# A change to a kernel

A Trainium2 kernel in Tile for eight cores. Each change is traced through the code before it is run; then its result is given, and at the end why.

## The inputs

From the reference program:

~~~python
D_MODEL = 1024
BATCH = 1
SEQ = 512
DEPTH = 2
D_FF = 2816
EPS = 1e-6
FOURIER_GROUPS = 8
FOURIER_GROUP_DIM = 128
FOURIER_WIDTH = FOURIER_GROUPS * FOURIER_GROUP_DIM
DIL_PAIRS = ((128, 1), (512, 4), (2048, 16))
DIL_HEADS_PER_GROUP = 2
DIL_HEAD_DIM = 64
DIL_HEADS = DIL_HEADS_PER_GROUP * len(DIL_PAIRS)
DIL_WIDTH = DIL_HEADS * DIL_HEAD_DIM
DIL_OUT_WIDTH = DIL_HEADS_PER_GROUP * DIL_HEAD_DIM
DIFF_HEADS = 4
DIFF_HEAD_DIM = 64
DIFF_QK_WIDTH = DIFF_HEADS * 2 * DIFF_HEAD_DIM
DIFF_V_DIM = 2 * DIFF_HEAD_DIM
DIFF_V_WIDTH = DIFF_HEADS * DIFF_V_DIM
SUBLN_EPS = 1e-5
Q_BLOCK = 128
IN_WIDTH = FOURIER_WIDTH + 3 * DIL_WIDTH + 2 * DIFF_QK_WIDTH + DIFF_V_WIDTH
N_BRANCHES = 3
NUM_BUCKETS = 32
MAX_DISTANCE = 1024
N_BIAS_HEADS = DIL_HEADS + DIFF_HEADS
NEG_INF = -1e30
kernel_name = "hybrid_gated_fourier_dilated_diff_encoder"
_drawn_inputs = setup_float32
def setup_float32(seed: int = 0) -> dict:
    key = jax.random.key(0)
    ks = jax.random.split(key, 26)
    def nrm(k, shape, fan_in):
        return jax.random.normal(k, shape, jnp.float32) * (fan_in ** -0.5)
    def gain(k, shape):
        return 1.0 + 0.05 * jax.random.normal(k, shape, jnp.float32)
    L = DEPTH
    return {
        "x": jax.random.normal(ks[0], (BATCH, SEQ, D_MODEL), jnp.float32),
        "g_ffn1": gain(ks[1], (L, D_MODEL)),
        "w_ffn1_gate": nrm(ks[2], (L, D_MODEL, D_FF), D_MODEL),
        "w_ffn1_up": nrm(ks[3], (L, D_MODEL, D_FF), D_MODEL),
        "w_ffn1_down": nrm(ks[4], (L, D_FF, D_MODEL), D_FF),
        "g_mix": gain(ks[5], (L, D_MODEL)),
        "w_in": nrm(ks[6], (L, D_MODEL, IN_WIDTH), D_MODEL),
        "w_gate": nrm(ks[7], (L, D_MODEL, N_BRANCHES * D_MODEL), D_MODEL),
        "b_gate": 0.02 * jax.random.normal(ks[8], (L, N_BRANCHES * D_MODEL), jnp.float32),
        "w_br_a": nrm(ks[9], (L, FOURIER_WIDTH, D_MODEL), FOURIER_WIDTH),
        "w_br_b": nrm(ks[10], (L, DIL_OUT_WIDTH, D_MODEL), DIL_OUT_WIDTH),
        "w_br_c": nrm(ks[11], (L, DIFF_V_WIDTH, D_MODEL), DIFF_V_WIDTH),
        "w_out": nrm(ks[12], (L, D_MODEL, D_MODEL), D_MODEL),
        "lam_q1": 0.1 * jax.random.normal(ks[13], (L, DIFF_HEAD_DIM), jnp.float32),
        "lam_k1": 0.1 * jax.random.normal(ks[14], (L, DIFF_HEAD_DIM), jnp.float32),
        "lam_q2": 0.1 * jax.random.normal(ks[15], (L, DIFF_HEAD_DIM), jnp.float32),
        "lam_k2": 0.1 * jax.random.normal(ks[16], (L, DIFF_HEAD_DIM), jnp.float32),
        "subln_g": gain(ks[17], (L, DIFF_V_DIM)),
        "rel_bias": 0.5 * jax.random.normal(ks[18], (NUM_BUCKETS, N_BIAS_HEADS), jnp.float32),
        "g_ffn2": gain(ks[19], (L, D_MODEL)),
        "w_ffn2_gate": nrm(ks[20], (L, D_MODEL, D_FF), D_MODEL),
        "w_ffn2_up": nrm(ks[21], (L, D_MODEL, D_FF), D_MODEL),
        "w_ffn2_down": nrm(ks[22], (L, D_FF, D_MODEL), D_FF),
        "g_final": gain(ks[23], (D_MODEL,)),
    }
def setup_float32(seed=0):
    import zlib
    import numpy as np
    out = dict(_drawn_inputs(seed))
    spreads = {}
    factors = {'b_gate': 8.0, 'lam_q1': 3.32, 'lam_k1': 2.879, 'lam_q2': 3.246, 'lam_k2': 3.84}
    for name, (base, spread) in spreads.items():
        noise = np.random.default_rng([zlib.crc32(name.encode()), seed]).standard_normal(out[name].shape)
        drawn = base * np.exp(spread * noise) if base else spread * noise
        out[name] = __import__('jax').numpy.asarray(drawn.astype(out[name].dtype))
    for name, factor in factors.items():
        out[name] = (out[name] * factor).astype(out[name].dtype)
    return out
def setup_inputs():
    return {k: jnp.asarray(v).astype(jnp.bfloat16) for k, v in setup_float32(0).items()}
~~~

## The kernel

This version passes the check below. Parts that the changes do not touch are left out, as marked.

~~~python
import math
import numpy as np
import ml_dtypes
import concourse.bass as bass
from concourse import mybir
BF = mybir.dt.bfloat16
F32 = mybir.dt.float32
ACT = mybir.ActivationFunctionType
ALU = mybir.AluOpType
AX = mybir.AxisListType
GROUPS = [list(range(8))]
ALLC = ("core_a", "core_b", "hbm")
S, D, DFF, L = 512, 1024, 2816, 2
FL = DFF // 8
NH = 2
TW = 32
NEG = -1e30
LEAD = 2.0
WARM = {(1, 1, 0): 12, (4, 1, 0): 12, (5, 1, 0): 4, (5, 1, 16): 6}
SPLIT = {"1": (1, 1), "2": (0, 1), "4": (1, 1), "5": (0, 1)}
WARM0 = 20
FFN_PRIO = {"silu": (8,), "ffn": (4, 1, 9, 0), "yp": (9,), "order": (3, 3, 1, 0), "start": (8, 7, 3, 6, 1)}
ORDERS = [
# ... lines 24 to 28 left out
PRIO = [
# ... lines 30 to 41 left out
def input_shard_spec():
    return {
        "w_ffn1_gate": (None, None, ALLC),
        "w_ffn1_up": (None, None, ALLC),
        "w_ffn1_down": (None, ALLC, None),
        "w_ffn2_gate": (None, None, ALLC),
        "w_ffn2_up": (None, None, ALLC),
        "w_ffn2_down": (None, ALLC, None),
        "w_out": (None, ALLC, None),
    }
class Sched:
    LAT = {"PE": 0.2, "ACT": 0.2, "DVE": 0.14, "POOL": 0.0, "DMA": 0.7, "LD": 2.0, "ST": 1.0}
    def __init__(self):
        self.free = {e: 0.0 for e in self.LAT}
        self.tasks, self.ev, self.n = [], {}, 0
        self.slots = {"g": [0.0] * 8}
        self.cur = None
        self.t = 0.0
    def spawn(self, gen, prio, at=0.0):
        t = {"k": (prio, self.n), "gen": gen, "ready": at, "pend": at, "op": None, "ev": None, "same": None}
        self.n += 1
        self.tasks.append(t)
        self.advance(t)
    def rel(self, pool):
        t = self.cur
        self.slots[pool].append(max(t["ready"], t["pend"]))
    def advance(self, t):
        while True:
# ... lines 70 to 72 left out
            except StopIteration:
                self.tasks.remove(t)
                return
            if r[0] == "ev":
                if r[1] not in self.ev:
                    t["ev"], t["op"] = r[1], None
                    return
                t["ready"] = max(t["ready"], self.ev[r[1]])
            elif r[0] in ("set", "post"):
                self.ev[r[1]] = max(t["ready"], t["pend"])
                if r[0] == "set":
                    t["ready"] = self.ev[r[1]]
                    t["same"] = None
                for o in list(self.tasks):
                    if o["ev"] == r[1]:
                        o["ev"] = None
                        o["ready"] = max(o["ready"], self.ev[r[1]])
                        self.advance(o)
                self.cur = t
# ... lines 92 to 96 left out
            else:
                t["op"] = r
                return
    def start(self, t):
        e = t["op"][0]
        ready = t["ready"]
        if e == "PE" and t["same"] == "PE":
            ready -= self.LAT["PE"]
        s = max(ready, self.free["DMA" if e == "LD" else e])
        for f in t["op"][2:]:
            if f in self.slots:
                if not self.slots[f]:
                    return None
                s = max(s, min(self.slots[f]))
        return s
    def run(self):
        while self.tasks:
            best, key = None, None
            for t in self.tasks:
                if t["op"] is None:
                    continue
                s = self.start(t)
                if s is not None and (key is None or (round(s, 2), t["k"]) < key):
                    best, key = t, (round(s, 2), t["k"])
            t, s = best, self.start(best)
            e, dur, flags = t["op"][0], t["op"][1], t["op"][2:]
            for f in flags:
                if f in self.slots:
                    self.slots[f].remove(min(self.slots[f]))
            self.t = s
            self.free["DMA" if e == "LD" else e] = s + dur
            done = s + dur + self.LAT[e]
            t["pend"] = max(t["pend"], done)
            if "nw" in flags:
                t["same"] = None
                t["ready"] = max(t["ready"], s)
            else:
                t["ready"], t["same"] = done, e
            t["op"] = None
            self.advance(t)
def PE(cols, *flags):
    return ("PE", cols / 1950.0, *flags)
def A(n, *flags):
    return ("ACT", 0.06 + n * 0.00084, *flags)
def V(n, *flags):
    return ("DVE", 0.07 + n * 0.00103, *flags)
def EV(*name):
    return ("ev", name)
def SET(*name):
    return ("set", name)
def POST(*name):
    return ("post", name)
def _bucket(rel):
    rel = np.asarray(rel)
    half, max_exact = 16, 8
    ret = np.where(rel > 0, half, 0)
    n = np.abs(rel)
    nf = np.maximum(n, 1).astype(np.float32)
    large = max_exact + (
        np.log(nf / np.float32(max_exact)) / np.float32(math.log(1024 / max_exact)) * np.float32(half - max_exact)
    ).astype(np.int32)
    large = np.minimum(large, half - 1)
    return ret + np.where(n < max_exact, n, large)
def _consts():
    b16 = ml_dtypes.bfloat16
# ... lines 162 to 165 left out
    g = np.arange(128)
    ang = 2 * np.pi * ((g[:, None] * g[None, :]) % 128) / 128
    cg = np.concatenate([np.cos(ang), np.sin(ang)], 1) / 16
    s = np.arange(512)
    ang = 2 * np.pi * ((s[:, None] * s[None, :257]) % 512) / 512
    cs = np.stack([np.cos(ang), -np.sin(ang)], 0) / 16
    cs[1, :, 256] = 0.0
    cs = cs.reshape(2, 4, 128, 257).transpose(2, 0, 1, 3).reshape(128, 2056)
    def seg(dist, valid, n):
        oh = np.zeros((33, n), np.float32)
        bk = _bucket(dist)
        for j in range(len(dist)):
            if valid[j]:
                oh[bk[j], j] = 1.0
            else:
                oh[32, j] = NEG
        return oh
    d = np.arange(1024) - 511
    oh_d = seg(d, np.ones(1024, bool), 1024)
# ... lines 185 to 189 left out
    oh = np.concatenate([oh_d, oh_0, oh_1, oh_2], 1)
    return eye.astype(b16), cg.astype(b16), cs.astype(b16), oh.astype(b16)
def kernel(tc, ins, outs):
    nc = tc.nc
# ... lines 194 to 204 left out
    sc = Sched()
    issued = []
    sends = []
    def exchange(dst, src, stream, **pattern):
        with tc.collective(replica_groups=GROUPS, shared_outs=[dst], sems=1, stream=stream) as c:
            inc = c.remote_dma_broadcast_einops(dst, src, remote_sem=c.sems[0], **pattern)
            if sends:
                tc.add_manual_dep(
                    c.last_trigger.ins, sends[-1].ins.name,
                    mybir.DependencyInfo(mybir.DependencyClass.NoSync, mybir.DependencyReason.DATA),
                    reason="order of sends",
                )
            sends.append(c.last_trigger)
            c.wait_inc(c.sems[0], inc, acquire=[dst])
    def mm(out, lhsT, rhs, start, stop):
        issued.append((sc.t, nc.tensor.matmul(out, lhsT=lhsT, rhs=rhs, start=start, stop=stop)))
    def tr(out, in_, idn):
        issued.append((sc.t, nc.tensor.transpose(out, in_, idn)))
    with ExitStack() as es:
        cp = es.enter_context(tc.sbuf_pool(name="const", bufs=1))
        wp = es.enter_context(tc.sbuf_pool(name="wts", bufs=1))
        ap = es.enter_context(tc.sbuf_pool(name="act", bufs=1))
        xp = es.enter_context(tc.sbuf_pool(name="xch", bufs=1))
        dp = es.enter_context(tc.tile_pool(name="dram", bufs=1, space=bass.MemoryType.DRAM))
        ps = es.enter_context(tc.psum_pool(name="ps", bufs=8))
        def ct(name, shape, dt=BF):
            return cp.tile(shape, dt, name=name)
        def gps(shape=(128, 512), dt=F32):
            return ps.tile(list(shape), dt, name="g")
        dps = tps = gps
        xt = ap.tile([128, 4, 1024], BF, name="xt", tag="ux")
# ... lines 236 to 271 left out
        W = {}
        chain, paced = [], [False]
        def wdma(out, in_):
            d = sp.dma_start(out=out, in_=in_)
            chain.append(d)
            if not paced[0]:
                if len(chain) > 8:
                    tc.add_manual_dep(
# ... lines 280 to 282 left out
                    )
                return
            while len(issued) > 1 and issued[1][0] < sc.t - LEAD:
                issued.pop(0)
            if issued and issued[0][0] < sc.t - LEAD:
                tc.add_manual_dep(
# ... lines 289 to 292 left out
        def piece(nbytes, run, out, in_):
            slow = 1.0 if paced[0] or len(chain) < 8 else 1.3
            yield ("LD", nbytes * slow / (360e3 if run >= 512 else 180e3), "nw")
            wdma(out, in_)
        def load_ffn(l, i):
            wg = wp.tile([128, 8, FL], BF, name="wg", bufs=2)
            wu = wp.tile([128, 8, FL], BF, name="wu", bufs=2)
            wd = wp.tile([128, 3, 1024], BF, name="wd", bufs=2)
            W["ffn", l, i] = (wg, wu, wd)
            n = 2 if (l, i) != (0, 1) else 4
            for c in range(0, 8, n):
                for t, nm in ((wg, "gate"), (wu, "up")):
                    src = ins[f"w_ffn{i}_{nm}"][l].rearrange("(c p) n -> p c n", p=128)
                    yield from piece(128 * n * FL * 2, 704, t[:, c:c + n], src[:, c:c + n])
            yield POST("wgu", l, i)
            if (l, i) == (0, 1):
# ... lines 309 to 312 left out
            for c in range(2):
                yield from piece(256e3, 2048, wd[:, c, :], src[c * 128:(c + 1) * 128])
            yield from piece(192e3, 2048, wd[0:96, 2, :], src[256:352])
            yield POST("wd", l, i)
        def load_tables():
            for h in range(NH):
                yield from piece(140e3, 2048, xrow[h * 32:(h + 1) * 32, :], x_in[0, bass.ds(pid * 32 + h * 256, 32), :])
            yield POST("xrow")
            par = pid % 2
            cls = pid % 4
            yield from piece(140e3, 2048, oh[:, 0:OH0], oh_d[:, bass.ds((1 - par) * 128, 896)])
            yield from piece(140e3, 2048, oh[:, OH0:OH1], oh_d[:, bass.ds((3 - cls) + 1024, 1024)])
            yield from piece(140e3, 2048, oh[:, OH1:OHE], oh_d[:, 2052:2564])
            yield POST("tab")
        def load_mix(l):
            wi = ins["w_in"][l]
            def cols(dst, off, n):
                step = 4 if n == 128 else 8
                for c in range(0, 8, step):
                    yield from piece(
                        step * n * 256, n * 2, dst[:, c:c + step],
                        wi[c * 128:(c + step) * 128, bass.ds(off, n)].rearrange("(c p) n -> p c n", p=128),
                    )
# ... lines 336 to 339 left out
            wk = w["k"] = wp.tile([128, 8, 128], BF, name="wk")
            yield from cols(wk[:], hd * 128 + C4, 128)
            wq = w["q"] = wp.tile([128, 8, 128], BF, name="wq")
            yield from cols(wq[:], hd * 128 + C3, 128)
            yield POST("wkq", l)
            wv = w["v"] = wp.tile([128, 8, 128], BF, name="wv")
            yield from cols(wv[:], hd * 128 + C5, 128)
            yield POST("wv", l)
            wb = w["b"] = wp.tile([128, 8, 576], BF, name="wb")
# ... lines 349 to 352 left out
            wf = w["f"] = wp.tile([128, 8, 128], BF, name="wf")
            yield from cols(wf[:], pid * 128, 128)
            yield POST("wf", l)
            wgt = w["g"] = wp.tile([128, 3, 8, 128], BF, name="wgt")
# ... lines 357 to 372 left out
            wa = w["a"] = wp.tile([128, 8, 128], BF, name="wa")
# ... lines 374 to 378 left out
            wbb = w["bb"] = wp.tile([64, 2, 128], BF, name="wbb")
            yield from piece(32e3, 256, wbb[:], ins["w_br_b"][l][:, bass.ds(pid * 128, 128)].rearrange("(c p) n -> p c n", p=64))
            wc = w["c"] = wp.tile([128, 4, 128], BF, name="wc")
            yield from piece(128e3, 256, wc[:], ins["w_br_c"][l][:, bass.ds(pid * 128, 128)].rearrange("(c p) n -> p c n", p=128))
            wo = w["o"] = wp.tile([128, 1, 1024], BF, name="wo")
            yield from piece(256e3, 2048, wo[:, 0, :], ins["w_out"][l])
            yield POST("wo", l)
        def loader():
            yield from load_ffn(0, 1)
            yield from load_tables()
            yield from load_mix(0)
            paced[0] = True
            yield from load_ffn(0, 2)
            yield EV("ffndone", 0)
            yield from load_ffn(1, 1)
            yield EV("mixdone", 0)
            yield from load_mix(1)
            yield EV("ffndone", 2)
            yield from load_ffn(1, 2)
        gT = ct("gT", [128, 64], F32)
        bgh = ct("bgh", [128, 6], F32)
        u_all = xp.tile([128, NH, 8, 8, TW], BF, name="u")
        xo = {}
        def rsqrt(dst, src, scale, eps, shape, nm):
            yield ("ACT", 2 * (0.15 + shape[1] * 0.00084) + 0.1)
            v = ap.tile(shape, F32, name=nm + "v")
            nc.scalar.activation(out=v[:], in_=src, func=ACT.Ln, scale=scale, bias=epsc[eps][0:shape[0]])
            nc.scalar.activation(out=dst, in_=v[:], func=ACT.Exp, scale=-0.5)
        def sigmoid(e, n):
            yield ("DVE", 0.2)
            nc.vector.tensor_scalar_min(out=e, in0=e, scalar1=1e16)
            yield A(n)
            nc.scalar.activation(out=e, in_=e, func=ACT.Ln, bias=1.0)
            yield A(n)
            nc.scalar.activation(out=e, in_=e, func=ACT.Exp, scale=-1.0)
        def start_gains():
            yield PE(64, "g")
            p = gps([128, 16], BF)
            tr(p[:], gfirst[:], eye[0:16, 0:16])
            yield V(16)
            nc.vector.tensor_copy(out=gT[:, 0:16], in_=p[:])
            sc.rel("g")
            yield SET("gT")
        def more_gains():
            yield PE(64, "g")
            p = gps([128, 48], BF)
            tr(p[:], grow[:], eye[0:48, 0:48])
            yield V(48)
            nc.vector.tensor_copy(out=gT[:, 16:64], in_=p[:])
            sc.rel("g")
            yield V(6)
            nc.vector.tensor_scalar(out=bgh[:], in0=gT[:, 58:64], scalar1=-1.0, scalar2=None, op0=ALU.mult)
        def first_norm(h):
            if h == 1:
                yield EV("x1")
            ss = ap.tile([128, 2], F32, name=f"fss{h}")
            j0 = ap.tile([128, 1024], BF, name=f"junk{h}", tag="tg0" if h == 0 else "tg2")
            j1 = ap.tile([128, 1024], BF, name=f"junkb{h}", tag="tg1" if h == 0 else "rc0s")
# ... lines 437 to 440 left out
            nc.vector.tensor_tensor_reduce(
                out=j1[:], in0=xs[:, 1], in1=xs[:, 1], scale=1.0, scalar=0.0, op0=ALU.mult, op1=ALU.add, accum_out=ss[:, 1:2]
            )
            yield ("join",)
            r = ap.tile([128, 2], F32, name=f"fr{h}")
            yield from rsqrt(r[:], ss[:], 1.0 / D, 1e-6, [128, 2], f"fs{h}")
            for b in range(2):
                yield ("DVE", 0.4, "nw") if b == 0 else ("DVE", 0.4)
                nc.vector.tensor_scalar(out=xs[:, b], in0=xs[:, b], scalar1=r[:, b:b + 1], scalar2=None, op0=ALU.mult)
            yield EV("gT")
            for c2 in range(4):
# ... lines 452 to 457 left out
                def evac(pt, c2):
                    for c in range(2):
                        cc = c2 * 2 + c
                        src = pt[:, c].rearrange("p b (r w) -> p (b r) w", w=TW)
                        if c2 % 2 == 0:
                            yield A(256, "nw")
                            nc.scalar.activation(out=u_all[:, h, :, cc, :], in_=src, func=ACT.Copy, scale=gT[:, cc:cc + 1])
                        else:
                            yield V(256, "nw")
                            nc.vector.tensor_scalar(out=u_all[:, h, :, cc, :], in0=src, scalar1=gT[:, cc:cc + 1], scalar2=None, op0=ALU.mult)
                    sc.rel("g")
                    yield SET("fe", h, c2)
                yield ("spawn", evac(pt, c2), 1)
            for c2 in range(4):
                yield EV("fe", h, c2)
            yield SET("u", 0, h, 0)
        def own_x():
            yield EV("xrow")
            yield PE(512, "g")
            xps = tps([128, 8, 64], BF)
            for c in range(8):
                tr(xps[:, c, :], xrow[:, c * 128:(c + 1) * 128], eye[0:64, 0:64])
            for h in range(NH):
                yield V(256, "nw")
                xo[-1, h] = ap.tile([128, 8, TW], F32, name=f"xo{h}", bufs=2)
                nc.vector.tensor_copy(out=xo[-1, h][:], in_=xps[:, :, h * TW:(h + 1) * TW])
            sc.rel("g")
            yield SET("own")
        GROW = [0, 16, 32, 8, 24, 40, 48]
        def u_part(h, w0, wn):
            return u_all[:, h].rearrange("p r c w -> p (r c w)")[:, 64 * w0:64 * (w0 + wn)].rearrange("p (r c w) -> p r c w", r=8, c=8)
        def parts(stage, h):
            return ((0, TW // 2), (TW // 2, TW // 2)) if SPLIT.get(str(stage), (0, 0))[h] else ((0, TW),)
        def backs(h, kt, wd, scale, stage):
            yp = ap.tile([128, 64 * TW], BF, name=f"yp{h}")
            rc = xp.tile([128, 64 * TW], BF, name=f"rc{h}")
            for w0, wn in parts(stage, h):
                part = [t[:, 64 * w0:64 * (w0 + wn)].rearrange("p (s c w) -> p s c w", s=8, c=8) for t in (yp, rc)]
                yield ("spawn", back(h, kt, wd, scale, stage, w0, wn, *part), 0)
        def back(h, kt, wd, scale, stage, w0, wn, yp, rc):
            part = "" if wn == TW else f"w{w0}"
            ws = slice(w0, w0 + wn)
            n = len(kt)
            def evac(c, k, pd, on_dve):
                dst = yp[:, :, c:c + k, :].rearrange("p s c w -> p c s w")
                if on_dve:
                    yield V(8 * wn * k)
                    nc.vector.tensor_copy(out=dst, in_=pd[:])
                else:
                    yield A(8 * wn * k)
                    nc.scalar.copy(out=dst, in_=pd[:])
                sc.rel("g")
                yield SET("yp", stage, h, w0, c)
            chunks = ((0, 2, 0), (2, 2, 0), (4, 2, 0), (6, 1, 0), (7, 1, 1)) if wn == TW else ((0, 2, 0), (2, 2, 1), (4, 2, 0), (6, 2, 1))
            for c, k, on_dve in chunks:
                yield PE(8 * wn * n * k, "g")
                pd = gps([128, k, 8, wn])
                for ci in range(k):
                    for j, (ht, rows) in enumerate(kt):
                        mm(
                            pd[:, ci], wd[0:rows, j, (c + ci) * 128:(c + ci + 1) * 128],
                            ht.rearrange("p (s w) -> p s w", w=TW)[:, :, ws], j == 0, j == n - 1,
                        )
                yield ("spawn", evac(c, k, pd, on_dve), FFN_PRIO["yp"][0])
            for c, _, _ in chunks:
                yield EV("yp", stage, h, w0, c)
            yield ("POOL", 0.6)
            exchange(
                rc.rearrange("p s c w -> p s (c w)"), yp.rearrange("p s c w -> p s (c w)"), f"s{h}{part}",
                rearrange="R p S f -> S p R f",
            )
            warm = WARM.get((stage, h, w0), 0)
            if warm:
                yield PE(0, "g", "nw")
                sm = tps([128, 8, wn])
                yield ("spawn", keep_warm(sm[:].rearrange("p c w -> p (c w)"), warm, "warm", stage, h, w0), 9)
            yield ("DMA", 1.46 * wn / TW)
            yield SET("a2a", stage, h, w0)
            if warm:
                yield EV("warm", stage, h, w0)
                yield PE(64 * wn)
            else:
                yield PE(64 * wn, "g")
                sm = tps([128, 8, wn])
            for r in range(8):
                mm(sm[:], ident, rc[:, r], r == 0 and not warm, r == 7)
            yield EV("own")
            yield V(8 * wn)
            if (stage, h) not in xo:
                xo[stage, h] = ap.tile([128, 8, TW], F32, name=f"xo{h}", bufs=2)
            xn = xo[stage, h][:, :, ws]
            nc.vector.scalar_tensor_tensor(
                out=xn, in0=sm[:], scalar=scale, in1=xo[stage - 1, h][:, :, ws], op0=ALU.mult, op1=ALU.add
            )
            sc.rel("g")
            g0 = GROW[stage + 1]
            xg = ap.tile([128, 8, wn], F32, name=f"xg{h}{part}")
            yield V(8 * wn, "nw")
            nc.vector.tensor_tensor(
                out=xg[:], in0=xn, in1=gT[:, g0:g0 + 8].unsqueeze(2).broadcast_to([128, 8, wn]), op=ALU.mult
            )
            yield A(8 * wn)
            sq = ap.tile([128, 8, wn], BF, name=f"sq{h}{part}")
# ... lines 561 to 565 left out
            r = ap.tile([128, wn], F32, name=f"r{h}{part}")
            yield from rsqrt(r[:], ss[:], 1.0 / D, 1e-6, [128, wn], f"rs{h}{part}")
            sc.rel("g")
            yield V(8 * wn)
            if stage < 5:
                xb = ap.tile([128, 8, wn], BF, name=f"xn{h}{part}")
                nc.vector.tensor_tensor(
                    out=xb[:], in0=xg[:], in1=r[:].unsqueeze(1).broadcast_to([128, 8, wn]), op=ALU.mult
                )
                yield ("POOL", 0.6)
                exchange(
                    u_part(h, w0, wn).rearrange("p r c w -> p r (c w)"), xb[:].rearrange("p c w -> p (c w)"), f"s{h}{part}",
                    repeat="R p f -> S p R f",
                )
                yield ("DMA", 1.46 * wn / TW)
                yield SET("u", stage + 1, h, w0)
                return
            xb = ap.tile([128, 2, wn, 4], BF, name=f"xl{h}{part}")
            nc.vector.tensor_tensor(
                out=xb[:].rearrange("p q w j -> p j q w"), in0=xg[:].rearrange("p (j q) w -> p j q w", q=2),
                in1=r[:].unsqueeze(1).unsqueeze(1).broadcast_to([128, 4, 2, wn]), op=ALU.mult,
            )
            m = 4 * wn
# ... lines 589 to 593 left out
            fin = ap.tile([m, 256], BF, name=f"fin{h}{part}")
# ... lines 595 to 597 left out
            rf = xp.tile([m, 8, 256], BF, name=f"rf{h}{part}", tag={0: "rA0", TW // 2: "rA1"}.get(h * (w0 + TW // 2), "rf"))
            exchange(rf[:], fin[:], f"s{h}{part}", repeat="R p f -> S p R f")
            yield ("DMA", 1.46 * wn / TW)
            yield ("ST", 0.4)
            nc.sync.dma_start(
                out=out[0, h * 256:(h + 1) * 256].rearrange("(r p) (j d) -> (p j) r d", p=TW, j=4)[4 * w0:4 * (w0 + wn)],
                in_=rf[:],
            )
            yield ("DMA", 1.46 * wn / TW)
        def ffn(l, i, stage):
            if stage == 0:
# ... lines 609 to 612 left out
            for h in range(NH):
                for w0, _ in parts(stage - 1, h):
                    yield EV("u", stage, h, w0)
                yield EV("wgu", l, i)
                wg, wu, wd = W["ffn", l, i]
                hT = ap.tile([128, 3, 256], BF, name=f"hT{h}")
                def silu(f, m, pg, pu):
                    yield A(256)
                    th = ap.tile([128, 256], F32, name="th", bufs=3)
                    nc.scalar.activation(out=th[0:m], in_=pg[0:m], func=ACT.Exp, scale=-1.0)
                    yield from sigmoid(th[0:m], 256)
                    yield V(256)
                    sl = ap.tile([128, 256], F32, name="sl", bufs=3)
                    nc.vector.tensor_tensor(out=sl[0:m], in0=th[0:m], in1=pg[0:m], op=ALU.mult)
                    sc.rel("g")
                    yield EV("up", stage, h, f)
                    yield V(256)
                    nc.vector.tensor_tensor(out=hT[0:m, f], in0=sl[0:m], in1=pu[f][0:m], op=ALU.mult)
                    sc.rel("g")
                    yield SET("hT", stage, h, f)
                pu = {}
                def moving(c):
                    if len(parts(stage - 1, h)) == 1:
                        return u_all[:, h, :, c, :]
                    two = u_all[:, h].rearrange("p r c w -> p (r c w)").rearrange("p (q r c w) -> p q r c w", q=2, r=8, c=8)
                    return two[:, :, :, c, :].rearrange("p q r w -> p r q w")
                for f, up in ORDERS[FFN_PRIO["order"][2 * l + i - 1]]:
                    m = min(128, FL - f * 128)
                    first = stage == 0 and h == 0 and f == 0 and not up
                    if first:
                        yield PE(2048)
                        p = first_p
                    else:
                        yield PE(2048, "g")
                        p = gps([128, 256])
                    for c in range(8):
                        mm(p[0:m], (wu if up else wg)[:, c, f * 128:f * 128 + m], moving(c), c == 0 and not first, c == 7)
                    if up:
                        pu[f] = p
                        yield SET("up", stage, h, f)
                    else:
                        yield ("spawn", silu(f, m, p, pu), FFN_PRIO["silu"][0])
                kt = [(hT[0:min(128, FL - f * 128), f], min(128, FL - f * 128)) for f in range(3)]
                for f in range(3):
                    yield EV("hT", stage, h, f)
                yield EV("wd", l, i)
                if h == 1:
                    yield SET("ffndone", stage)
                yield ("spawn", backs(h, kt, wd, 0.5, stage), 0)
        def keep_warm(p, n, *event):
            for j in range(n):
                yield PE(256, "nw")
                mm(p, idle[:, 0:128], idle[:, 0:p.shape[-1]], j == 0, False)
            yield SET(*event)
        HD = ct("HD", [128, 2, 512])
        HB = ct("HB", [128, 768])
        lamb = ct("lamb", [128, 2], F32)
        def tables():
            yield EV("tab")
            wrow = ap.tile([1, OHE], BF, name="wrow")
            for a, e, j in ((0, 512, 0), (512, OH0, 0), (OH0, 1408, 1), (1408, OH1, 1), (OH1, OH2, 2), (OH2, OHE, 3)):
                yield PE(e - a, "g")
                pw = gps([1, e - a])
                mm(pw[:], rb[:, j:j + 1], oh[:, a:e], True, True)
                yield A(e - a)
                nc.scalar.copy(out=wrow[:, a:e], in_=pw[:])
                sc.rel("g")
            yield ("LD", 0.05)
            scr = dp.tile([1, OHE], BF, name="scr")
            nc.sync.dma_start(out=scr[:], in_=wrow[:])
            base = scr[:]
            def hankel(off, step, n):
                return bass.AP(tensor=base.tensor, offset=base.offset + off, ap=[[step, 128], [1, n]])
            yield V(256)
            lf = ct("lf", [1, 2, 128], F32)
            for j in range(2):
                nc.vector.tensor_tensor(out=lf[:, j, :], in0=lamr[:, 2 * j, :], in1=lamr[:, 2 * j + 1, :], op=ALU.mult)
            yield V(256)
            ls = ct("ls", [1, 2, 2], F32)
            nc.vector.tensor_reduce(out=ls[:], in_=lf[:].rearrange("p a (l n) -> p a l n", l=2), axis=AX.X, op=ALU.add)
            yield A(4)
            le = ct("le", [1, 2, 2], F32)
# ... lines 695 to 699 left out
            for l in range(2):
                nc.vector.tensor_scalar(
                    out=lm[:, l:l + 1], in0=lm[:, l:l + 1], scalar1=-(0.8 - 0.6 * math.exp(-0.3 * l)), scalar2=None, op0=ALU.add
                )
            onef = ct("onef", [1, 128], F32)
# ... lines 705 to 713 left out
            for t, n in ((HD[:, 0], 512), (HD[:, 1], 512), (HB[:, 0:512], 512), (HB[:, 512:768], 256)):
                yield PE(n, "g")
                p = gps([128, n])
                mm(p[:], rev, t, True, True)
                yield A(n)
                nc.scalar.activation(out=t, in_=p[:], func=ACT.Copy, scale=-1.0)
                sc.rel("g")
            yield PE(64, "g")
            pl = tps([128, 2])
            mm(pl[:], onef[:], lm[:], True, True)
            yield V(2)
            nc.vector.tensor_copy(out=lamb[:], in_=pl[:])
            sc.rel("g")
            yield SET("tables")
        def add_bias(lg, nb, low):
            nc.vector.tensor_tensor_reduce(
                out=lg[:], in0=lg[:], in1=nb, scale=1.0, scalar=3e38, op0=ALU.add, op1=ALU.min, accum_out=low
            )
        def mixer(l, stage):
            yield EV("u", stage, 0, 0)
            ux = ap.tile([128, 8, 512], BF, name="ux", tag="ux")
            uc = ap.tile([128, 8, 128], BF, name="uc")
            kT = ap.tile([128, 512], BF, name="kT")
            qT = ap.tile([128, 2, 128], BF, name="qT")
            k0 = ap.tile([128, 512], BF, name="k0")
            vB = ap.tile([128, 6, 64], BF, name="vB")
            vD = ap.tile([128, 4, 128], BF, name="vD")
            fT = ap.tile([128, 512], BF, name="fT")
            Bm = ap.tile([128, 4, 256], BF, name="Bm")
            tg = [ap.tile([128, 512], F32, name=f"tg{b}") for b in range(3)]
            mT = ap.tile([128, 512], BF, name="mT")
            rA = [xp.tile([128, 8, 256], BF, name=f"rA{h}") for h in range(NH)]
            rB = xp.tile([64, 8, 128], BF, name="rB")
            rC = [xp.tile([128, 8, 128], BF, name=f"rC{h}") for h in range(NH)]
            vcls = vpid % 4
            w = W["mix", l]
            def proj(wt, h, m=128):
                p = dps([128, 256])
                for c in range(8):
                    mm(p[0:m], wt[:, c], u_all[:, h, :, c, :], c == 0, c == 7)
                return p
            def spread(h):
                yield EV("u", stage, h, 0)
                yield V(512)
                nc.vector.tensor_copy(
                    out=uc[:, :, h * 64:(h + 1) * 64].rearrange("p c (r w) -> p c r w", r=8),
                    in_=u_all[:, h].rearrange("p r c (w k) -> p c r w k", k=4)[:, :, :, :, bass.ds(vcls, 1)]
                    .rearrange("p c r w k -> p c r (w k)"),
                )
                yield SET("uc", l, h)
                for q in range(2):
                    yield V(512)
                    o = h * 256 + q * 128
                    nc.vector.tensor_copy(
                        out=ux[:, :, o:o + 128].rearrange("p c (r w) -> p c r w", r=4),
                        in_=u_all[:, h, 4 * q:4 * q + 4].rearrange("p r c w -> p c r w"),
                    )
                    yield SET("ux", l, 2 * h + q)
            def kq(h):
# ... lines 773 to 776 left out
                def ek(p):
                    yield A(256)
                    nc.scalar.copy(out=kT[:, h * 256:(h + 1) * 256], in_=p[:])
                    sc.rel("g")
                    yield SET("kT", l, h)
# ... lines 782 to 786 left out
                yield A(128)
                nc.scalar.activation(out=qT[:, h], in_=p[:], func=ACT.Copy, scale=-0.125)
                sc.rel("g")
                yield SET("qT", l, h)
            def vals(h):
                yield EV("wv", l)
                for j in range(2 * h, 2 * h + 2):
# ... lines 794 to 796 left out
                    for c in range(8):
                        mm(pv[:], ux[:, c, j * 128:(j + 1) * 128], w["v"][:, c, :], c == 0, c == 7)
                    def ev(j, pv):
                        yield V(128)
                        nc.vector.tensor_copy(out=vD[:, j, :], in_=pv[:])
                        sc.rel("g")
                        yield SET("v", l, j)
                    yield ("spawn", ev(j, pv), PRIO[l]["vals"][h])
            def four_in(h):
                yield EV("u", stage, h, 0)
                yield EV("wf", l)
                yield PE(2048, "g")
                p = proj(w["f"], h)
                yield A(256)
                nc.scalar.copy(out=fT[:, h * 256:(h + 1) * 256], in_=p[:])
                sc.rel("g")
                yield SET("fT", l, h)
# ... lines 814 to 831 left out
            def gates(h):
                yield EV("u", stage, h, 0)
                for b in range(3):
# ... lines 835 to 837 left out
                    def eg(b, p):
                        yield A(256)
                        nc.scalar.activation(
                            out=tg[b][:, h * 256:(h + 1) * 256], in_=p[:], func=ACT.Exp, scale=-1.0,
                            bias=bgh[:, 3 * l + b:3 * l + b + 1],
                        )
                        sc.rel("g")
                        yield from sigmoid(tg[b][:, h * 256:(h + 1) * 256], 256)
                        yield SET("tg", l, h, b)
                    yield ("spawn", eg(b, p), 5)
            def diff(jq):
# ... lines 849 to 856 left out
                dg = ap.tile([128, 2, 128], BF, name="dg", bufs=2)
                Ps = [ap.tile([128, 512], BF, name=f"P{m}", bufs=2) for m in range(2)]
                def soft(m, lg):
                    yield V(512)
                    mx = ap.tile([128, 1], F32, name=f"mx{m}", bufs=2)
                    add_bias(lg, HD[:, jq], mx[:])
                    yield A(720)
                    sm = ap.tile([128, 1], F32, name=f"sm{m}", bufs=2)
                    nc.scalar.activation(out=Ps[m][:], in_=lg[:], func=ACT.Exp, scale=-1.0, bias=mx[:], accum_out=sm[:])
                    sc.rel("g")
                    yield V(1)
                    rc = ap.tile([128, 1], F32, name=f"rcp{m}", bufs=2)
                    nc.vector.reciprocal(out=rc[:], in_=sm[:])
                    yield V(128)
                    if m == 0:
                        nc.vector.tensor_scalar(out=dg[:, 0], in0=ident, scalar1=rc[:], scalar2=None, op0=ALU.mult)
                    else:
                        nc.vector.tensor_scalar(
                            out=dg[:, 1], in0=ident, scalar1=rc[:], scalar2=lamb[:, l:l + 1], op0=ALU.mult, op1=ALU.mult
                        )
                    yield SET("P", l, jq, m)
# ... lines 878 to 884 left out
                aT = ap.tile([128, 4, 128], BF, name="aT", bufs=2)
                def ea(k, pt):
                    if k == 0:
                        yield V(256)
                        nc.vector.tensor_copy(out=aT[:, 0:2], in_=pt[:])
                    else:
                        yield A(256)
                        nc.scalar.copy(out=aT[:, 2:4], in_=pt[:])
                    sc.rel("g")
                    yield SET("aT", l, jq, k)
# ... lines 895 to 911 left out
                sqd = ap.tile([128, 128], F32, name="sqd")
                ssd = ap.tile([128, 1], F32, name=f"ssd{jq}")
                nc.scalar.activation(out=sqd[:], in_=po[:], func=ACT.Square, accum_out=ssd[:])
                rr = ap.tile([128, 1], F32, name=f"rr{jq}")
                yield from rsqrt(rr[:], ssd[:], 1.0 / 128, 1e-5, [128, 1], f"sl{jq}")
                yield V(180)
                on = ap.tile([128, 128], BF, name="on", bufs=2)
                nc.vector.tensor_scalar(out=on[:], in0=po[:], scalar1=rr[:], scalar2=0.2 + 0.6 * math.exp(-0.3 * l), op0=ALU.mult, op1=ALU.mult)
                sc.rel("g")
                yield PE(128, "g")
# ... lines 922 to 924 left out
                oT = ap.tile([128, 128], BF, name="oT", bufs=2)
                nc.scalar.activation(out=oT[:], in_=pt2[:], func=ACT.Copy, scale=gT[:, 56 + l:57 + l])
                sc.rel("g")
                yield ("POOL", 0.6)
# ... lines 929 to 933 left out
            def merge(jq):
                yield EV("wo", l)
                yield EV("rC", l, jq)
                yield EV("tg", l, jq, 2)
                hs = slice(jq * 256, (jq + 1) * 256)
                def gated(p, b, nm):
                    t = ap.tile([128, 256], F32, name=nm, bufs=2)
                    nc.vector.tensor_tensor(out=t[:], in0=p[:], in1=tg[b][:, hs], op=ALU.mult)
                    sc.rel("g")
                    return t
                yield PE(1024, "g")
                p = gps([128, 256])
                for h4 in range(4):
                    mm(p[:], w["c"][:, h4, :], rC[jq][:, 2 * h4:2 * h4 + 2, :].rearrange("p a b -> p (a b)"), h4 == 0, h4 == 3)
                yield V(256)
                m2 = gated(p, 2, "m2")
                yield EV("rA", l, jq)
                yield EV("tg", l, jq, 0)
                yield PE(2048, "g")
                p = gps([128, 256])
                for r in range(8):
                    mm(p[:], w["a"][:, r, :], rA[jq][:, r, :], r == 0, r == 7)
                yield V(256)
                m0 = gated(p, 0, "m0")
                yield V(256)
                m02 = ap.tile([128, 256], F32, name="m02", bufs=2)
                nc.vector.tensor_tensor(out=m02[:], in0=m0[:], in1=m2[:], op=ALU.add)
                yield EV("rB", l)
                yield EV("tg", l, jq, 1)
                yield PE(512, "g")
                p = gps([128, 256])
                for sl in range(2):
                    mm(
                        p[:], w["bb"][:, sl, :], rB[:, sl * 4:(sl + 1) * 4, jq * 64:(jq + 1) * 64].rearrange("p r i -> p i r"),
                        sl == 0, sl == 1,
                    )
                yield V(256)
                m1 = gated(p, 1, "m1")
                yield V(256)
                nc.vector.tensor_tensor(out=mT[:, hs], in0=m02[:], in1=m1[:], op=ALU.add)
                yield ("spawn", backs(jq, [(mT[:, hs], 128)], w["o"], 1.0, stage), 0)
                if jq == 1:
                    yield SET("mixdone", l)
            qk = ap.tile([128, 3, 128], BF, name="qk")
            def qkc(h):
                yield EV("uc", l, h)
                yield EV("wb", l)
                cs_ = slice(h * 64, (h + 1) * 64)
                def eq(j, pq):
                    if j == 0:
                        yield A(64)
                        nc.scalar.activation(out=qk[:, 0, cs_], in_=pq[:], func=ACT.Copy, scale=-0.125)
                    elif j == 1:
                        yield V(64)
                        nc.vector.tensor_scalar(out=qk[0:64, 1, cs_], in0=pq[0:64], scalar1=-0.125, scalar2=None, op0=ALU.mult)
                        yield V(64)
                        nc.vector.tensor_copy(out=qk[64:128, 1, cs_], in_=pq[64:128])
                    else:
                        yield A(64)
                        nc.scalar.copy(out=qk[0:64, 2, cs_], in_=pq[0:64])
                    sc.rel("g")
                    yield SET("qk", l, h, j)
                for j, (a, m) in enumerate(((128, 128), (256, 128), (384, 64))):
                    yield PE(512, "g")
                    pq = gps([128, 64])
                    for c in range(8):
                        mm(pq[0:m], w["b"][:, c, a:a + m], uc[:, c, cs_], c == 0, c == 7)
                    yield ("spawn", eq(j, pq), 2)
# ... lines 1002 to 1014 left out
            def dil():
# ... lines 1016 to 1024 left out
                mx2 = ap.tile([128, 3], F32, name="mx2")
                lgs = []
                for j, (a, n, rows, qj, key) in enumerate((
                    (0, 512, slice(0, 64), 0, k0[0:64]), (512, 128, slice(64, 128), 0, qk[64:128, 1, :]),
                    (640, 128, slice(0, 64), 1, qk[0:64, 2, :]),
                )):
                    yield PE(n, "g")
                    lg = gps([128, n])
                    mm(lg[:], qk[rows, qj, :], key, True, True)
                    lgs.append((lg, a, n))
                    def mxj(j, lg, a, n):
                        yield V(n)
                        add_bias(lg, HB[:, a:a + n], mx2[:, j:j + 1])
                        yield SET("mx", l, j)
# ... lines 1039 to 1042 left out
                mxb = ap.tile([128, 1], F32, name="mxb")
                nc.vector.tensor_reduce(out=mxb[:], in_=mx2[:], axis=AX.X, op=ALU.min)
                PB = ap.tile([128, 768], BF, name="PB")
                sb2 = ap.tile([128, 3], F32, name="sb2")
                for j, (lg, a, n) in enumerate(lgs):
                    yield A(n + 200)
                    nc.scalar.activation(out=PB[:, a:a + n], in_=lg[:], func=ACT.Exp, scale=-1.0, bias=mxb[:], accum_out=sb2[:, j:j + 1])
                    sc.rel("g")
                yield V(3)
                sbs = ap.tile([128, 1], F32, name="sbs")
                nc.vector.reduce_sum(out=sbs[:], in_=sb2[:], axis=AX.X)
                yield V(1)
                rbs = ap.tile([128, 1], F32, name="rbs")
                nc.vector.reciprocal(out=rbs[:], in_=sbs[:])
                yield V(128)
                dgb = ap.tile([128, 128], BF, name="dgb")
                nc.vector.tensor_scalar(out=dgb[:], in0=ident, scalar1=rbs[:], scalar2=None, op0=ALU.mult)
                PT = ap.tile([128, 6, 128], BF, name="PT")
                for a, n in ((0, 3), (3, 3)):
# ... lines 1062 to 1065 left out
                    def ep(a, n, pt):
                        if a == 0:
                            yield A(n * 128)
                            nc.scalar.copy(out=PT[:, a:a + n, :], in_=pt[:])
                        else:
                            yield V(n * 128)
                            nc.vector.tensor_copy(out=PT[:, a:a + n, :], in_=pt[:])
                        sc.rel("g")
                        yield SET("PT", l, a)
# ... lines 1075 to 1085 left out
                yb = ap.tile([64, 128], BF, name="yb")
# ... lines 1087 to 1092 left out
            def channels(h):
                yield EV("fT", l, h)
                yield EV("cs", l)
                yield PE(512, "g")
                pb = gps([128, 2, 256])
                for ji in range(2):
                    j = h * 2 + ji
                    mm(pb[:, ji], fT[:, j * 128:(j + 1) * 128], cg[:], True, True)
                yield A(512)
                nc.scalar.copy(out=Bm[:, h * 2:h * 2 + 2, :], in_=pb[:])
                sc.rel("g")
                yield SET("Bm", l, h)
            def positions():
# ... lines 1106 to 1108 left out
                for q in (1, 0):
# ... lines 1110 to 1113 left out
                    if q == 1:
                        def es(py):
                            yield A(257)
                            nc.scalar.copy(out=sn[:], in_=py[:])
                            sc.rel("g")
                            yield SET("sn", l)
                        sn = ap.tile([128, 257], F32, name="sn")
                        yield ("spawn", es(py), PRIO[l]["positions"][0])
                yield EV("sn", l)
                for h in range(NH):
                    yield V(256)
                    ya = ap.tile([128, 256], BF, name=f"ya{h}")
                    if h == 0:
                        nc.vector.tensor_tensor(out=ya[:], in0=py[:, 0:256], in1=sn[:, 0:256], op=ALU.add)
                    else:
                        nc.vector.tensor_tensor(out=ya[:, ::-1], in0=py[:, 1:257], in1=sn[:, 1:257], op=ALU.subtract)
                        sc.rel("g")
                    yield ("spawn", send_a(h, ya), PRIO[l]["positions"][0])
            def send_a(h, ya):
                yield ("POOL", 0.6)
                exchange(rA[h][:], ya[:], f"a{h}", repeat="R p f -> S p R f")
                yield ("DMA", 1.46)
                yield SET("rA", l, h)
            pr = PRIO[l]
            for h in range(NH):
                for f in (spread, kq, diff, kv0, four_in, vals, gates, qkc, channels):
                    yield ("spawn", f(h), pr[f.__name__][h])
# ... lines 1141 to 1158 left out
~~~

## The check

Each version is built for the chip and then run in the instruction-level simulator with its race detector on. The run must end, and the outputs must be finite and agree with the reference within bounds. A version can fail by a data race, a semaphore race, a deadlock, NaN or inf, wrong values, a read of memory that it has not written, or a refusal by the build. The simulator fills memory that was never written with NaN and refuses most reads of bytes that still belong to an earlier tile. Tile gives a tile its slot at its first write; tiles of one tag take their slots in the order in which the code first writes them, while other ready work may be reordered; a deadlock over slots is found when the kernel is built. The race detector takes semaphore waits and drains, with what follows from them, as order. Queue order serves between TensorE's matmuls and transposes, except in the row-tile case below; on another engine it does not order a compute instruction's write after an earlier compute instruction's read, whatever the distance. It also counts as data races, when nothing orders them, two engines on one PSUM bank and 32-partition quadrant, reads included; two matmuls from different row tiles of one tiling mode into one bank and quadrant; and two Pool instructions in which different Q7 cores both read or both write the same 16 partitions, the cores being counted from each operand's start partition. A wait on an engine's compute instruction covers its earlier compute instructions. Most reads of SBUF or PSUM bytes last written under another tensor's name are refused, padding included.

## Change 1, to the kernel above

~~~diff
--- before.py
+++ after.py
@@ -488,14 +488,16 @@
             return u_all[:, h].rearrange("p r c w -> p (r c w)")[:, 64 * w0:64 * (w0 + wn)].rearrange("p (r c w) -> p r c w", r=8, c=8)
         def parts(stage, h):
             return ((0, TW // 2), (TW // 2, TW // 2)) if SPLIT.get(str(stage), (0, 0))[h] else ((0, TW),)
-        def backs(h, kt, wd, scale, stage):
+        def backs(h, kt, wd, scale, stage, event=None):
             yp = ap.tile([128, 64 * TW], BF, name=f"yp{h}")
             rc = xp.tile([128, 64 * TW], BF, name=f"rc{h}")
             for w0, wn in parts(stage, h):
                 part = [t[:, 64 * w0:64 * (w0 + wn)].rearrange("p (s c w) -> p s c w", s=8, c=8) for t in (yp, rc)]
-                yield ("spawn", back(h, kt, wd, scale, stage, w0, wn, *part), 0)
-        def back(h, kt, wd, scale, stage, w0, wn, yp, rc):
+                yield ("spawn", back(h, kt, wd, scale, stage, w0, wn, *part, event), 0)
+        def back(h, kt, wd, scale, stage, w0, wn, yp, rc, event):
             part = "" if wn == TW else f"w{w0}"
+            if event:
+                yield EV(*event, w0)
             ws = slice(w0, w0 + wn)
             n = len(kt)
             def evac(c, k, pd, on_dve):
@@ -516,7 +518,7 @@
                     for j, (ht, rows) in enumerate(kt):
                         mm(
                             pd[:, ci], wd[0:rows, j, (c + ci) * 128:(c + ci + 1) * 128],
-                            ht.rearrange("p (s w) -> p s w", w=TW)[:, :, ws], j == 0, j == n - 1,
+                            ht(w0, wn), j == 0, j == n - 1,
                         )
                 yield ("spawn", evac(c, k, pd, on_dve), FFN_PRIO["yp"][0])
             for c, _, _ in chunks:
@@ -652,7 +654,10 @@
                         yield SET("up", stage, h, f)
                     else:
                         yield ("spawn", silu(f, m, p, pu), FFN_PRIO["silu"][0])
-                kt = [(hT[0:min(128, FL - f * 128), f], min(128, FL - f * 128)) for f in range(3)]
+                def rows(f):
+                    m = min(128, FL - f * 128)
+                    return lambda w0, wn, t=hT: t[0:m, f].rearrange("p (s w) -> p s w", w=TW)[:, :, w0:w0 + wn], m
+                kt = [rows(f) for f in range(3)]
                 for f in range(3):
                     yield EV("hT", stage, h, f)
                 yield EV("wd", l, i)
@@ -741,7 +746,7 @@
             fT = ap.tile([128, 512], BF, name="fT")
             Bm = ap.tile([128, 4, 256], BF, name="Bm")
             tg = [ap.tile([128, 512], F32, name=f"tg{b}") for b in range(3)]
-            mT = ap.tile([128, 512], BF, name="mT")
+            mT = ap.tile([128, NH, 2, 8, TW // 2], BF, name="mT")
             rA = [xp.tile([128, 8, 256], BF, name=f"rA{h}") for h in range(NH)]
             rB = xp.tile([64, 8, 128], BF, name="rB")
             rC = [xp.tile([128, 8, 128], BF, name=f"rC{h}") for h in range(NH)]
@@ -967,11 +972,19 @@
                         p[:], w["bb"][:, sl, :], rB[:, sl * 4:(sl + 1) * 4, jq * 64:(jq + 1) * 64].rearrange("p r i -> p i r"),
                         sl == 0, sl == 1,
                     )
-                yield V(256)
-                m1 = gated(p, 1, "m1")
-                yield V(256)
-                nc.vector.tensor_tensor(out=mT[:, hs], in0=m02[:], in1=m1[:], op=ALU.add)
-                yield ("spawn", backs(jq, [(mT[:, hs], 128)], w["o"], 1.0, stage), 0)
+                def token_part(t, q):
+                    return t.rearrange("p (s q w) -> p q s w", q=2, s=8)[:, q]
+                ev = ("mT", l, jq)
+                kt = [(lambda w0, wn: mT[:, jq, w0 * 2 // TW], 128)]
+                yield ("spawn", backs(jq, kt, w["o"], 1.0, stage, ev), 0)
+                for q in range(2):
+                    yield V(128)
+                    m1 = ap.tile([128, 8, TW // 2], F32, name="m1", bufs=2)
+                    nc.vector.tensor_tensor(out=m1[:], in0=token_part(p[:], q), in1=token_part(tg[1][:, hs], q), op=ALU.mult)
+                    yield V(128)
+                    nc.vector.tensor_tensor(out=mT[:, jq, q], in0=token_part(m02[:], q), in1=m1[:], op=ALU.add)
+                    yield SET(*ev, q * TW // 2)
+                sc.rel("g")
                 if jq == 1:
                     yield SET("mixdone", l)
             qk = ap.tile([128, 3, 128], BF, name="qk")
~~~

### Trace

**1. The hunks in order.**
- `backs`/`back` gain `event`. `back` opens with `if event: yield EV(*event, w0)`. Tiles `yp{h}` and `rc{h}` are as before.
- The matmul moving operand becomes `ht(w0, wn)` in place of a rearranged slice.
- In `ffn`, `kt` holds pairs built by `rows(f)` over `hT`.
- `mT` changes from `[128, 512]` to `[128, NH, 2, 8, TW // 2]`, tag `mT`, one slot.
- In `merge`, the spawn of `backs` moves ahead of the writes. The m1 product and the sum into `mT` run in two token halves, with one `SET` each. `m1` becomes `[128, 8, 16]` F32 with two slots. `sc.rel("g")` follows the loop.

**2. Do the event names meet?** The mixers use stages 1 and 4: `GROW[stage + 1]` and `SPLIT` place them after ffn stages 0 and 3. The exact stage numbers are passed in omitted lines. `SPLIT["1"]` and `SPLIT["4"]` are both `(1, 1)`, so `parts` returns `((0, 16), (16, 16))` for either h. `back` then waits on `("mT", l, jq, 0)` and `("mT", l, jq, 16)`. `merge` runs `SET(*ev, q * TW // 2)`: q = 0 gives 0, and q = 1 gives 1·32//2 = 16. The names are equal tuples, and l and jq keep the four merges apart. With ffn `event` is None and no wait is made. Had a mixer stage been unsplit, the only wait would be on w0 = 0 while the index covered half; that rests on the stage numbers, and `WARM`'s keys (1,1,0) and (4,1,0) next to `xo[stage - 1, h]` agree with 1 and 4.

**3. Is the moving operand the right one for the mixer?** The lambda is `mT[:, jq, w0 * 2 // TW]`. For w0 = 0 the index is 0; for w0 = 16 it is 32//32 = 1. The result is [128, 8, 16], and the output `pd[:, ci]` of `gps([128, k, 8, wn])` is [128, 8, 16]. The old operand was `mT[:, hs]` viewed as (s 8, w 32) and cut to `w0:w0+16`, so element (s, w) was token s·32 + w0 + w. The new write uses `"p (s q w) -> p q s w", q=2, s=8`, where w = 256/16 = 16 and half q, element (s, w) is token s·32 + q·16 + w. The same token lands at the same place, so the values agree.

**4. Does the ffn lambda bind the right things?** `return lambda w0, wn, t=hT: ..., m` parses as a tuple of the lambda and m, since an unparenthesised comma ends a lambda body. The pair unpacks as `(ht, rows)` in `back`. `f` and `m` are locals of each `rows` call, giving m = 128, 128, 96. `t=hT` is fixed at the call, so h = 1 rebinding `hT` does not disturb h = 0. The view is [m, 8, wn], as before. For an unsplit stage wn = 32 gives all of it.

Does the mixer's lambda suffer late binding? It captures `mT` (local to that mixer) and `jq` (argument of that `merge`), neither of which is rebound.

**5. Can a read of `mT` be written into the program before its write?** The spawn runs `backs` at once, which calls `ap.tile` for `yp`, `xp.tile` for `rc`, and spawns two `back` generators. Each stops at its `EV`, because the name is not in `self.ev`. In the set branch of `advance`, the generator has already issued the `tensor_tensor` into `mT[:, jq, q]` before yielding `SET`. The waiter is resumed only then, and only as far as its `PE` request. So the write of half q precedes every matmul on half q in the traced order, and Tile makes the RAW wait. Half 1 may be written while half 0 is being read; the two are 128 adjacent elements each, disjoint in the new layout. All 128 partitions and all 8×16 columns are written, so nothing is read unwritten.

**6. Does calling `tile()` for `yp` and `rc` earlier matter?** A slot is given at first write, not at the call. First write of `yp{h}` is still an `evac` inside `back`, after the event. Printed code makes no other tile of those tags between; `junkb1` uses tag `rc0s`, in the other pool. Closed.

**7. PSUM slots: is p held safely?** `merge` asks for "g" three times. `gated` releases twice (m2, m0), and the new line `sc.rel("g")` releases the third after both reads. Between the third request and that release, only two pairs of `V(128)` and two sets are yielded, none of them wanting a "g" slot. So `merge` cannot wait on a slot held by its own waiters. When `back` for w0 = 0 is resumed inside the set, it only posts a request; the set branch then restores `self.cur = t`, so the release is charged to `merge`. The spawn branch is in the omitted part of `advance`, but a `V` step lies between the spawn and the release. A new `pd` is traced only after some release is recorded, so at most eight tiles are live in code order and no slot cycle forms.

**8. Operands of the new DVE instructions.** The first has `in0` p in PSUM, `in1` tg in SBUF and output m1 in SBUF. The Trainium skill's PSUM page allows a VectorE instruction at most one tensor input from PSUM, and here there is exactly one. The second has both inputs in SBUF, m02 and m1, starting at partition 0. All shapes are [128, 8, 16], and strides of 32 along s are ordinary steps inside a partition. PE writes to other "g" tiles go to other banks, because every tile of this PSUM pool is padded to a bank. p itself was finished by its two matmuls, and Tile orders the reads after them.

**9. `m1` slots.** Two slots, four tiles per layer, each created just before its write and read by the next traced VectorE instruction of the same generator. A third tile waits only on reads already traced. The m1→mT read-after-write on VectorE needs a semaphore by the skill's VectorE page, and Tile supplies it as for any tile. Size falls from 1024 to 512 bytes per slot, and `mT` stays 1024 bytes, so no space is gained or lost dangerously.

**10. Exchange order and weight reuse.** `exchange` chains each trigger to `sends[-1]`, which is already traced, so an earlier w0 = 0 send cannot form a cycle. The per-part streams `s{h}w0`, `s{h}w16` are unchanged. `mixdone` for l still follows jq = 1's loop. It lets `load_mix(1)` rewrite `wo` only at the end of that loader; the w0 = 0 back now starts before `mixdone`, and the w0 = 16 back starts with it as formerly. Layer 1's `mT` is first written long after layer 0's reads are traced, since `mixer(1)` waits on `u` of its stage.

**11. Weighing.** No fault was met. The riskiest new access is the w0 = 0 matmul reading `mT[:, jq, 0]` before half 1 exists; `yield SET(*ev, q * TW // 2)` after that half's write, together with the half-major layout, closes it. What stays open is the different traced order that the changed times bring elsewhere. The forecast is that the version passes.

Verdict before the run: it passes the check (chance of passing: 88 in 100).

### Result

The version passed the check.

## Why change 1 passed

A near version read memory that it had not written, or went out of bounds:

~~~text
concourse.bass_interp.WorkerFailure: Worker process crashed during simulation: 1 (exit code 1), 2 (exit code 1), 3 (exit code 1), 4 (exit code 1), 5 (exit code 1), 6 (exit code 1), 7 (exit code 1), 8 (exit code 1)
Worker 1 raised RuntimeError: Attempt to read data for sbuf tensor hT1_380 (id: 52) accessed memory that's uninitialized
(The other workers' errors are in this exception's `raised`, and on stderr.)
~~~

From that version to this one:

~~~diff
--- before.py
+++ after.py
@@ -657,5 +657,5 @@
                 def rows(f):
                     m = min(128, FL - f * 128)
-                    return lambda w0, wn: hT[0:m, f].rearrange("p (s w) -> p s w", w=TW)[:, :, w0:w0 + wn], m
+                    return lambda w0, wn, t=hT: t[0:m, f].rearrange("p (s w) -> p s w", w=TW)[:, :, w0:w0 + wn], m
                 kt = [rows(f) for f in range(3)]
                 for f in range(3):
~~~

Easiest to break is the ffn operand, because `ht(w0, wn)` is now evaluated inside `back`, when the matmul is traced, and no longer when `kt` is built.

In between, `ffn` goes on. After spawning `backs` for h = 0 it enters h = 1, and once its events are set it runs `hT = ap.tile([128, 3, 256], BF, name=f"hT{h}")`, rebinding the name. `back` for h = 0 may still be waiting for its PE turns.

`t=hT` holds the tile of the h for which `rows(f)` ran, and `m` and `f` are locals of that call. The earlier kernel was protected because `kt` held ready-made slices.

The near version differs only in lacking this default. Its lambda looks up `hT` late, and the message names `hT1_380` as uninitialized. The message names no instruction, but only this operand differs between the versions, and for h = 1 the late lookup finds the same tile. The reader is therefore a down-projection matmul of h = 0 directed at the h = 1 tile before `silu` had written the bytes it reads. Had `hT1` been written by then, the result would likely have been wrong values (not run).

The deciding rule is Python's closure binding, from the code. The simulator's refusal of unwritten bytes comes from the message.

The trace in hindsight. The forecast was right. Step 4 decided it: "`t=hT` is fixed at the call, so h = 1 rebinding `hT` does not disturb h = 0", which is the fault the near version shows. The closing step ranked another access riskiest, a judgement only. No step's conclusion is false, but step 7's "only two pairs of `V(128)` and two sets" leaves out the spawn of `backs`, which is also yielded there and takes no "g" slot for `merge`. Recounted: `rows` gives 128, 128 and 96; `merge` asks for "g" three times and releases three times. Step 2 rested on left-out lines for the mixers' stage numbers, and steps 5 and 7 on the unseen spawn branch of `advance`. The pass settles for the simulator that the event names meet and that the changed traced order builds and runs without a race; it says nothing about the chip.

To carry over. When an operand slice becomes a lambda called later from a spawned generator, check each captured name for rebinding by the enclosing loop before the call, and find the default argument or per-call local that fixes it.
